# A change to a kernel

A Trainium2 kernel in Tile. Each change is traced through the code before it is run; then its result is given, and at the end why.

## The inputs

From the reference program:

~~~python
D_MODEL = 1024
BATCH = 1
SEQ = 512
DEPTH = 2
DEC_BATCH = 8
DEC_SEQ = 1
PAST_LEN = 4096
PAGE_SIZE = 128
D_INNER = D_MODEL
N_HEADS = 4
HEAD_DIM = D_INNER // N_HEADS
MCONV_W = 4
CCONV_W = 31
CHUNK = 64
N_SPLITS = 7
EPS = 1e-6
kernel_name = "hybrid_mlstm_conformer_conv_decode_step"
_first_inputs = setup_inputs
~~~

The reference program's inputs, by name, type and shape:

~~~text
x_prompt: float32 [1, 512, 1024]
x_sample: float32 [8, 1, 1024]
c_prompt: float32 [1, 1024]
c_sample: float32 [8, 1024]
state_mlstm_C: float32 [2, 8, 4, 256, 256]
state_mlstm_n: float32 [2, 8, 4, 256]
state_mlstm_m: float32 [2, 8, 4]
state_mlstm_conv: float32 [2, 8, 3, 1024]
state_conv: float32 [2, 8, 30, 1024]
w_ada: float32 [2, 1024, 3072]
b_ada: float32 [2, 3072]
norm_w: float32 [2, 1024]
w_in: float32 [2, 1024, 7168]
mconv_w: float32 [2, 4, 1024]
mconv_b: float32 [2, 1024]
w_q: float32 [2, 4, 256, 256]
w_k: float32 [2, 4, 256, 256]
w_v: float32 [2, 4, 256, 256]
w_gate: float32 [2, 3072, 8]
b_gate: float32 [2, 8]
gn_w: float32 [2, 1024]
skip: float32 [2, 1024]
w_br_m: float32 [2, 1024, 1024]
cconv_w: float32 [2, 31, 1024]
cconv_b: float32 [2, 1024]
cln_w: float32 [2, 1024]
cln_b: float32 [2, 1024]
w_br_c: float32 [2, 1024, 1024]
w_out: float32 [2, 1024, 1024]
final_norm_w: float32 [1024]
~~~

## The kernel

This version passes the check below. Parts that the changes do not touch are left out, as marked.

~~~python
from contextlib import ExitStack
import numpy as np
import concourse.bacc as bacc
import concourse.bass as bass
import concourse.tile as tile
from concourse import mybir
from concourse.bass_utils import run_bass_kernel_spmd
from concourse.masks import make_identity
F32 = mybir.dt.float32
F32R = mybir.dt.float32r
I32 = mybir.dt.int32
AF = mybir.ActivationFunctionType
ALU = mybir.AluOpType
AX = mybir.AxisListType
PSUM = bass.MemoryType.PSUM
DRAM = bass.MemoryType.DRAM
L = 2
D = 1024
KT = D // 128
TP = 512
TS = 8
T = TP + TS
HT = T // 2
QT = T // 4
ET = T // 8
H = 4
DH = 256
# ... lines 28 to 32 left out
EPS = 1e-6
NEG = -1e30
NPAIR = 40
RAWB = 2
S8B = 3
WB = 3
T5B = 4
KO = 6
M_SPLIT = 4
F_V = 10
F_QK = 8
F_H = 0
F_GM = 7
F_Z = 7
F_ZL = 0
O_BADA = 0
O_NORM = 24
O_WG = 0
O_MCB = O_WG + 192
O_GN = O_MCB + 8
O_SKIP = O_GN + 8
O_CCB = O_SKIP + 8
O_CLW = O_CCB + 8
O_CLB = O_CLW + 8
O_MCW = O_CLB + 8
O_CCW = O_MCW + KT * W4
NV = O_CCW + KT * W31
PR_GAB = 0
PR_XM = 8
PR_ZM = 12
PR_GMB = 16
PR_ZC = 24
PR_GC = 28
PR_BRC = 32
PR_OUT = 36
def build(nc, tc, ctx, ap):
    def pool(name, bufs=1, **kw):
        return ctx.enter_context(tc.tile_pool(name=name, bufs=bufs, **kw))
    const = pool("const")
    big = pool("big")
    wts = pool("wts")
    s8 = pool("s8")
    tmp = pool("tmp")
    sml = pool("sml")
    psp = pool("psp", space=PSUM)
    dr = pool("dr", space=DRAM)
    v, s, g, te = nc.vector, nc.scalar, nc.gpsimd, nc.tensor
    ident = const.tile([128, 128], F32, name="ident")
    make_identity(nc, ident)
    sel32 = const.tile([128, 32], F32, name="sel32")
    selt = tmp.tile([128, 32], F32, tag="t520", bufs=T5B, name="selt")
# ... lines 84 to 86 left out
    unused = const.tile([128, 1], F32, name="unused")
    v.tensor_reduce(out=unused, in_=sel32[:, 0:S0], op=ALU.add, axis=AX.X)
    ones = const.tile([128, 128], F32, name="ones")
    v.memset(ones, 1.0)
    selg = const.tile([128, 128], F32, name="selg")
# ... lines 92 to 96 left out
    selr = const.tile([128, 16], F32R, name="selr")
# ... lines 98 to 100 left out
    identr = const.tile([128, 128], F32R, name="identr")
    s.copy(identr, ident)
    mneg0 = tmp.tile([128, 128], F32, tag="t520", bufs=T5B, name="mneg0")
    g.memset(mneg0, 0.0)
    g.affine_select(out=mneg0, in_=mneg0, pattern=[[1, 128]], compare_op=ALU.is_ge,
                    fill=NEG, base=0, channel_multiplier=-1)
    mneg = const.tile([128, 128], F32R, name="mneg")
    s.copy(mneg, mneg0)
    mk = const.tile([16, 4], F32, name="mk")
    g.memset(mk, 1.0)
    g.affine_select(out=mk, in_=mk, pattern=[[4, 4]], compare_op=ALU.is_gt, fill=0.0, base=4, channel_multiplier=-1)
    fnw = const.tile([128, KT], F32, name="fnw")
    nc.sync.dma_start(fnw, ap["fnw"])
    zq = const.tile([128, KT * TS * TS + 32], F32, name="zq")
    v.memset(zq, 0.0)
    ur = const.tile([128, TP], F32R, name="ur")
    v.memset(ur.bitcast(F32), 0.0)
    vtok = const.tile([128, V1], F32, name="vtok")
    v.memset(vtok, 1.0)
    def pm(name, tag="m", bufs=3):
        return psp.tile([128, 512], F32, tag=tag, bufs=bufs, name=name)
    HALF = (slice(0, HT), slice(HT, T))
    class Pairs:
        def __init__(self, tag, dt, name):
            self.tiles = [big.tile([128, 2, T], dt, tag=f"{tag}{i}", name=name) for i in range(KT // 2)]
        def __getitem__(self, ix):
            _, k, c = ix
            return self.tiles[k // 2][:, k % 2, c]
        def tail(self, i, n):
            return self.tiles[i][:, :, T - n:T]
    def t520(name):
        return tmp.tile([128, T], F32, tag="t520", bufs=T5B, name=name)
    def rsqrt(vv, shape, tag):
        yi = sml.tile(shape, I32, tag="yi" + tag, bufs=1, name="yi")
        t = sml.tile(shape, F32, tag="yt" + tag, bufs=1, name="yt")
        y = yi.bitcast(F32)
        v.tensor_scalar(out=yi, in0=vv.bitcast(I32), scalar1=-0.5, scalar2=1597463007.0,
                        op0=ALU.mult, op1=ALU.add)
        for _ in range(3):
            v.tensor_tensor(out=t, in0=y, in1=y, op=ALU.mult)
            v.scalar_tensor_tensor(out=t, in0=t, scalar=-0.5, in1=vv, op0=ALU.mult, op1=ALU.mult)
            v.scalar_tensor_tensor(out=y, in0=t, scalar=1.5, in1=y, op0=ALU.add, op1=ALU.mult)
        return y
    def split_w(src, n, w=1024, place=(None, None)):
        out = []
        for i in range(n):
            sl = wts.tile([128, w], F32, tag="raw", bufs=RAWB, name="raw")
# ... lines 148 to 150 left out
            else:
                hi = wts.tile([128, w], F32R, tag="whi", bufs=WB, name="whi")
                lo = wts.tile([128, w], F32R, tag="wlo", bufs=WB, name="wlo")
            s.copy(hi, sl)
            g.tensor_tensor(out=lo, in0=sl, in1=hi.bitcast(F32), op=ALU.subtract)
            out.append((hi, lo))
        return out
    def dense(w, xh, xl, nk, evac, halves=(0, 1)):
        hi, lo = w
        for c in halves:
            p = pm("pd", "d")
            n = 0
            for k in range(nk):
                ws = slice(k * 128, (k + 1) * 128)
                for a, b in ((hi, xh), (hi, xl), (lo, xh)):
                    mm = te.matmul(p[:, 0:HT], a[:, ws], b[:, k, HALF[c]], start=(n == 0), stop=(n == 3 * nk - 1))
                    n += 1
            evac(HALF[c], p[:, 0:HT])
        return mm
    def col_sums(acc, src, first, last):
        for j in range(4):
            te.matmul(acc[32 * j:32 * j + 32, 0:QT], ones[:, 0:32], src[:, j * QT:(j + 1) * QT],
                      start=first, stop=last)
    def col_bcast(src, name):
        ps = []
        for c in range(2):
            p = pm(name)
            for j in range(2):
                te.matmul(p[:, j * QT:(j + 1) * QT],
                          ident[:, 64 * c + 32 * j:64 * c + 32 * j + 1].to_broadcast([128, 128]), src,
                          start=True, stop=True)
            ps.append(p[:, 0:HT])
        return ps
    def sum_sq(x):
        acc = pm("rms")
        for k in range(KT):
            sq = t520("sq")
            if k % 2:
                v.tensor_tensor(out=sq, in0=x[:, k, :], in1=x[:, k, :], op=ALU.mult)
            else:
                s.activation(sq, x[:, k, :], AF.Square)
            col_sums(acc, sq, k == 0, k == KT - 1)
        return acc
    def presum(total, sq, first, cols=slice(0, T)):
        if first:
            g.tensor_copy(total[:, cols], sq[:, cols])
        else:
            g.tensor_tensor(out=total[:, cols], in0=total[:, cols], in1=sq[:, cols], op=ALU.add)
    def rstd_of(acc):
        var = sml.tile([128, QT], F32, tag="var", bufs=1, name="var")
        v.tensor_scalar(out=var, in0=acc[:, 0:QT], scalar1=1.0 / D, scalar2=EPS, op0=ALU.mult, op1=ALU.add)
        return rsqrt(var, [128, QT], "q")
    cT = const.tile([128, KT, 32], F32, name="cT")
    v.memset(cT, 0.0)
    cin = tmp.tile([128, KT, 9], F32, tag="t520", bufs=T5B, name="cin")
    nc.sync.dma_start(cin, ap["cT"])
    s.activation(cT[:, :, 0:9], cin, AF.Silu)
    def dense_pair(w0, w1, xh, xl, evac0, evac1, hook):
        accs = []
        for i, w in enumerate((w0, w1)):
            for c in range(2):
                p = pm("pd", "d") if i == 0 else pm("pd", "cv", 2)
                accs.append((w, c, p, (evac0, evac1)[i]))
        def step(acc, k):
            (hi, lo), c, p, _ = acc
            ws = slice(k * 128, (k + 1) * 128)
            for i, (a, b) in enumerate(((hi, xh), (hi, xl), (lo, xh))):
                te.matmul(p[:, 0:HT], a[:, ws], b[:, k, HALF[c]], start=(k == 0 and i == 0),
                          stop=(k == KT - 1 and i == 2))
        for k in range(KO):
# ... lines 221 to 227 left out
    def ada_start(l):
        avec = sml.tile([128, 32], F32, tag="avec", bufs=2, name="avec")
        nc.sync.dma_start(avec, ap["avec"][l])
        mod = sml.tile([128, 24, 9], F32, tag="mod", bufs=2, name="mod")
        sa = sml.tile([128, KT, 9], F32, tag="sa", bufs=2, name="sa")
        return avec, mod, sa
    def ada_tile(tag):
        if tag in "kv":
            return [big.tile([128, 2, 512], F32, tag=f"{tag}{i}", name="wada") for i in range(4)]
        raw = big.tile([128, 4, 2, 512], F32, tag=tag, name="wada")
        return [raw[:, i] for i in range(4)]
    def ada_half(l, c, raw, kp, eng=nc.sync):
        for i in range(kp, kp + 2):
            eng.dma_start(raw[i], ap["w_ada"][l, c, i])
    def ada_load(l, c, tag):
        raw = ada_tile(tag)
        for kp in range(0, 4, 2):
            ada_half(l, c, raw, kp)
        return raw
    def ada_chunk(l, adas, c, tag, ps=("m", 3)):
        return ada_mul(adas, c, ada_load(l, c, tag), ps)
    def ada_mul(adas, c, raw, ps=("m", 3), stream=False):
        vec, mod, sa = adas
        acc = pm("ada", *ps)
        for n in range(KT):
            k = n if stream else KT - 1 - n
# ... lines 254 to 257 left out
        def tail():
            pt = pm("adat", *ps)
            ks = slice(c * 4, c * 4 + 4)
            for i in range(4):
# ... lines 262 to 271 left out
    def shift_at(k):
        return 4 * (k // 2) + 2 + k % 2
    def pcol(vec, o, k):
        return vec[:, o + k:o + k + 1]
    def split_act(hi, lo, src, eng=None):
        s.copy(hi, src)
        (eng or v).tensor_tensor(out=lo, in0=src, in1=hi.bitcast(F32), op=ALU.subtract)
    def residual(x, xo, mod, m):
        def ev(c, p):
            n = HT if c is HALF[0] else HT - TS
            v.scalar_tensor_tensor(out=x[:, m, c.start:c.start + n], in0=p[:, 0:n], scalar=mod[:, 16 + m, 0:1],
                                   in1=xo[:, c.start:c.start + n], op0=ALU.mult, op1=ALU.add)
            if n < HT:
                ts_ = sml.tile([128, TS], F32, tag="ots", bufs=2, name="ots")
                v.tensor_tensor(out=ts_, in0=p[:, n:HT], in1=mod[:, 16 + m, 1:9], op=ALU.mult)
                ev.last = v.tensor_tensor(out=x[:, m, TP:T], in0=ts_, in1=xo[:, TP:T], op=ALU.add)
        return ev
    def last_out(x, x_src, mod, mh, ml):
        accs = [pm("rmsn"), pm("rmsn")]
        total = s8.tile([128, T], F32, tag="s4", bufs=2, name="total")
        w = {}
        xo = big.tile([128, KT, T], F32, tag="u", name="xo")
# ... lines 294 to 309 left out
        def inv_rms(c):
            var = sml.tile([128, ET], F32, tag="var", bufs=1, name="var")
            v.tensor_scalar(out=var, in0=accs[c][:, 0:ET], scalar1=1.0 / D, scalar2=EPS, op0=ALU.mult, op1=ALU.add)
            return rsqrt(var, [128, ET], "q")
        def spread(r):
            p = pm("frb")
            for j in range(4):
                te.matmul(p[:, j * ET:(j + 1) * ET], ident[:, 32 * j:32 * j + 1].to_broadcast([128, 128]), r,
                          start=True, stop=True)
            rbs = t520("rbs")
            s.copy(rbs[:, 0:HT], p[:, 0:HT])
            return p, rbs
        def write(c, p, rbs, order):
            for k0 in order:
                for k in (k0, k0 + 1):
                    if k < 6:
                        v.tensor_tensor(out=x[:, k, HALF[c]], in0=x[:, k, HALF[c]], in1=p[:, 0:HT], op=ALU.mult)
                    else:
                        g.tensor_tensor(out=x[:, k, HALF[c]], in0=x[:, k, HALF[c]], in1=rbs[:, 0:HT], op=ALU.mult)
                nc.sync.dma_start(ap["o_y"][:, k0:k0 + 2, HALF[c]], x[:, k0:k0 + 2, HALF[c]])
        def place(i):
            if KT - M_SPLIT <= i < KT - 2:
                b = i - (KT - M_SPLIT)
                return tuple(big.tile([128, 2, T], F32R, tag=f"k{2 * b + j}", name="wk").rearrange("p a t -> p (a t)")
                             for j in range(2))
# ... lines 335 to 348 left out
        r = inv_rms(1)
        with tc.issue_after(ev.last.ins):
            write(0, *pr, (4,))
        write(1, *spread(r), (0, 2, 6, 4))
    x = big.tile([128, KT, T], F32, tag="xc", name="x")
# ... lines 354 to 358 left out
    for l in range(L):
# ... lines 360 to 366 left out
            def scale_x(ks):
                for k in ks:
                    for c in range(2):
                        v.tensor_tensor(out=x[:, k, HALF[c]], in0=x[:, k, HALF[c]], in1=rb[c], op=ALU.mult)
            scale_x(range(2))
            ada_mul(adas, 0, raws[0], ("d", 3), True)()
        hh = big.tile([128, KT, T], F32R, tag="hh", name="hh")
        hl = big.tile([128, KT, T], F32R, tag="hl", name="hl")
        def norm_in(k):
            sk = shift_at(k)
            t = t520("hx")
            if l == 0:
                s.activation(hh[:, k, 0:TP], x[:, k, 0:TP], AF.Identity, scale=sa[:, k, 0:1], bias=mod[:, sk, 0:1])
                v.tensor_scalar(out=t[:, 0:TP], in0=x[:, k, 0:TP], scalar1=sa[:, k, 0:1], scalar2=mod[:, sk, 0:1],
                                op0=ALU.mult, op1=ALU.add)
                last = v.tensor_tensor(out=hl[:, k, 0:TP], in0=t[:, 0:TP], in1=hh.bitcast(F32)[:, k, 0:TP],
                                       op=ALU.subtract)
            else:
                for c in range(2):
                    v.scalar_tensor_tensor(out=t[:, HALF[c]], in0=x[:, k, HALF[c]], scalar=sa[:, k, 0:1], in1=rb[c],
                                           op0=ALU.mult, op1=ALU.mult)
                s.activation(hh[:, k, 0:TP], t[:, 0:TP], AF.Identity, bias=mod[:, sk, 0:1])
                last = v.scalar_tensor_tensor(out=hl[:, k, 0:TP], in0=t[:, 0:TP], scalar=mod[:, sk, 0:1],
                                       in1=hh.bitcast(F32)[:, k, 0:TP], op0=ALU.add, op1=ALU.subtract)
            if k % 2 == 1:
                ks = slice(k - 1, k + 1)
                hs = sml.tile([128, 2, TS], F32, tag="hs", bufs=2, name="hs")
# ... lines 394 to 398 left out
                split_act(hh[:, ks, TP:T], hl[:, ks, TP:T], hs)
            return last
        u = None
        def hook(k):
            nonlocal u
            if l == 0 and k % 2 == 1:
                c = (k + 1) // 2
                ada_mul(adas, c, raws[c], stream=True)()
                for i in range(2):
                    norm_in(2 * c + i)
            if k == KO - 1:
                u = big.tile([128, KT, T], F32, tag="u", name="u")
        for k in range(KT if l else 2):
            last = norm_in(k)
        if l == 0:
            with tc.issue_after(last.ins):
                scale_x(range(2, KT))
        filler = []
        def fill(n):
            for _ in range(min(n, len(filler))):
                filler.pop(0)()
        vec = sml.tile([128, NV], F32, tag="vec", bufs=1, name="vec")
        nc.sync.dma_start(vec, ap["vec"][l])
        rows = sml.tile([48, 9], F32, tag="rows", bufs=1, name="rows")
        nc.sync.dma_start(rows, ap["rows"][l])
        def conv31_sample(k):
            us = sml.tile([128, W31, TS], F32, tag="us", bufs=1, name="us")
            nc.sync.dma_start(us[:, 0:W31 - 1], ap["conv"][l, k])
            v.tensor_copy(us[:, W31 - 1], u[:, k, TP:T])
            nc.sync.dma_start(ap["o_conv_s"][l, k], us[:, 1:W31])
            pr = tmp.tile([128, W31, TS], F32, tag="t520", bufs=T5B, name="upr")
            cw = vec[:, O_CCW + k * W31:O_CCW + (k + 1) * W31]
            v.tensor_tensor(out=pr, in0=us, in1=cw.unsqueeze(2).to_broadcast([128, W31, TS]), op=ALU.mult)
            v.tensor_reduce(out=u[:, k, TP:T], in_=pr.rearrange("p w b -> p b w"), op=ALU.add, axis=AX.X)
            v.tensor_scalar(out=u[:, k, TP:T], in0=u[:, k, TP:T], scalar1=pcol(vec, O_CCB, k), scalar2=None,
                            op0=ALU.add)
        def conv31_tasks(k):
            acc = []
            def wcol(sft):
                o = O_CCW + k * W31 + W31 - 1 - sft
                return vec[:, o:o + 1]
            def first():
                acc.extend(psp.tile([128, TP], F32, tag="cv", bufs=2, name="cv") for _ in range(2))
                v.tensor_scalar(out=acc[0], in0=u[:, k, 0:TP], scalar1=wcol(0), scalar2=pcol(vec, O_CCB, k),
                                op0=ALU.mult, op1=ALU.add)
            def second():
                v.memset(acc[1][:, 0:2], 0.0)
                v.tensor_scalar(out=acc[1][:, 2:TP], in0=u[:, k, 0:TP - 2], scalar1=wcol(2), scalar2=None,
                                op0=ALU.mult)
            def tap(a, sft):
                v.scalar_tensor_tensor(out=acc[a][:, sft:TP], in0=u[:, k, 0:TP - sft], scalar=wcol(sft),
                                       in1=acc[a][:, sft:TP], op0=ALU.mult, op1=ALU.add)
            def last():
                o = t520("co")
                v.scalar_tensor_tensor(out=o[:, 1:TP], in0=u[:, k, 0:TP - 1], scalar=wcol(1),
                                       in1=acc[1][:, 1:TP], op0=ALU.mult, op1=ALU.add)
                v.tensor_copy(u[:, k, 0:1], acc[0][:, 0:1])
                v.tensor_tensor(out=u[:, k, 1:TP], in0=acc[0][:, 1:TP], in1=o[:, 1:TP], op=ALU.add)
            return [first, second] + [lambda sft=sft: tap(1 - sft % 2, sft) for sft in range(3, W31)] + [last]
        def gab_b(k, raw=False, w=None):
            wb, wa = w or split_w(ap["wst"][l, PR_GAB + k], 2)
            sg = t520("sg")
            def evb(c, p):
                if raw or w:
                    s.copy(sg[:, c], p)
                    if w and c is HALF[1]:
                        s.activation(sg, sg, AF.Sigmoid)
                else:
                    s.activation(sg[:, c], p, AF.Sigmoid)
            def eva(c, p):
                v.tensor_tensor(out=u[:, k, c], in0=p, in1=sg[:, c], op=ALU.mult)
            def gab_a():
                if w:
                    dense_pair(wb, wa, hh, hl, evb, eva, hook)
                    mm = None
                else:
                    mm = dense(wa, hh, hl, KT, eva)
                nc.sync.dma_start(ap["o_conv_p"][l, :, k], u[:, k, TP - W31 + 1:TP])
                conv31_sample(k)
                filler.extend(conv31_tasks(k))
                return mm
            if not w:
                dense(wb, hh, hl, KT, evb)
                if raw:
                    s.activation(sg, sg, AF.Sigmoid)
            return gab_a
        def gab(k, raw=False, w=None):
            return gab_b(k, raw, w)()
        mtail = sml.tile([128, KT, W4 - 1], F32, tag="mtail", name="mtail")
        def proj(w, src, dst, h, sc):
            for m in range(2):
                wm = tuple(a[:, m * 256:(m + 1) * 256] for a in w)
                if sc is None:
                    dense(wm, src[:, 0], src[:, 1], 2, lambda c, p: s.copy(dst[:, 2 * h + m, c], p))
                else:
                    mm = dense(wm, src[:, 0], src[:, 1], 2,
                               lambda c, p: s.activation(dst[:, 2 * h + m, c], p, AF.Copy, scale=sc))
            return mm if sc is not None else None
        def do_xm(h):
            ws = split_w(ap["wst"][l, PR_XM + h], 2)
            xm = s8.tile([128, 2, T], F32, tag="s4", bufs=2, name="xm")
            xms = s8.tile([128, 2, 2, T], F32R, tag="s8", bufs=S8B, name="xms")
            acs = sml.tile([128, 2, TS], F32, tag="acs", bufs=2, name="acs")
            for j in range(2):
                k = 2 * h + j
                def ev(c, p):
                    s.copy(xm[:, j, c], p)
                    s.copy(xms[:, 0, j, c], p)
                dense(ws[j], hh, hl, KT, ev)
                v.tensor_tensor(out=xms[:, 1, j], in0=xm[:, j], in1=xms.bitcast(F32)[:, 0, j], op=ALU.subtract)
                g.tensor_copy(mtail[:, k, :], xm[:, j, TP - W4 + 1:TP])
                cw = O_MCW + k * W4
                ac = pm("ac")
                s.activation(ac, xm[:, j, 0:TP], AF.Copy, scale=vec[:, cw + 3:cw + 4])
                for sft in range(1, W4):
# ... lines 514 to 517 left out
            xw = sml.tile([128, 2, W4, TS], F32, tag="xw", bufs=2, name="xw")
# ... lines 519 to 521 left out
            xp = sml.tile([128, 2, W4, TS], F32, tag="xp", bufs=2, name="xp")
# ... lines 523 to 528 left out
        def do_v(h, xms):
            proj(split_w(ap["wqkv"][l, h][:, 1024:1536], 1, 512)[0], xms, vv, h, None)
        def do_qk(h):
            w = split_w(ap["wqkv"][l, h][:, 0:1024], 1)[0]
            xcs = s8.tile([128, 2, 2, T], F32R, tag="s8", bufs=S8B, name="xcs")
            for j in range(2):
                k = 2 * h + j
                s.copy(xcs[:, 0, j], xc[:, k, :])
                v.tensor_tensor(out=xcs[:, 1, j], in0=xc[:, k, :], in1=xcs.bitcast(F32)[:, 0, j], op=ALU.subtract)
                g.tensor_scalar(out=xc[:, k, :], in0=xc[:, k, :], scalar1=pcol(vec, O_SKIP, k), scalar2=1.0,
                                op0=ALU.mult, op1=ALU.mult)
            proj(tuple(a[:, 0:512] for a in w), xcs, q, h, None)
            return proj(tuple(a[:, 512:1024] for a in w), xcs, kk, h, DH ** -0.5)
# ... lines 542 to 548 left out
        xc = big.tile([128, KT, T], F32, tag="xc", name="xc")
        q = big.tile([128, KT, T], F32, tag="q", name="q")
# ... lines 551 to 553 left out
        for h in range(H):
            if h + 1 < H:
                xms[h + 1] = do_xm(h + 1)
            else:
                gab(1)
            fill(F_V)
            do_v(h, xms.pop(h))
            mm = do_qk(h)
            fill(F_QK)
        nc.sync.dma_start(ap["o_mconv_p"][l], mtail)
        gsb = t520("gsb")
        mkx = t520("mkx")
        s.copy(mkx[0:16, 0:TP].rearrange("p (b c) -> p b c", b=4), mk.unsqueeze(2).to_broadcast([16, 4, 128]))
        g4 = s8.tile([48, 4, T], F32, tag="s8", bufs=S8B, name="g4")
        gif, ge, gw, logf = (g4[:, i, :] for i in range(4))
        sxt = s8.tile([128, 2 * T], F32, tag="s4", bufs=2, name="sxt")
# ... lines 570 to 572 left out
        srcs = [(t, 2 * h + j) for h in range(H) for t in (2, 0, 1) for j in range(2)]
        pgs = [pm("pg") for _ in HALF]
        with tc.issue_after(mm.ins):
            for r in range(6):
                for n, c in enumerate(HALF):
# ... lines 578 to 582 left out
        for n, c in enumerate(HALF):
            s.copy(gsb[:, c], pgs[n][:, 0:HT])
            pf = pm("pf")
            te.matmul(pf[:, 0:HT], selg, gsb[:, c], start=True, stop=True)
            s.activation(gif[0:48, c], pf[0:48, 0:HT], AF.Identity, bias=rows[:, 0:1])
# ... lines 588 to 590 left out
        v.scalar_tensor_tensor(out=ge[32:48], in0=gw[32:48], scalar=-1.0, in1=ge[32:48],
                               op0=ALU.add, op1=ALU.subtract)
        s.activation(gw[32:48], gw[32:48], AF.Ln)
        v.tensor_tensor(out=gw[32:48], in0=gw[32:48], in1=ge[32:48], op=ALU.subtract)
        v.scalar_tensor_tensor(out=logf[0:16], in0=gif[32:48], scalar=0.0, in1=gw[32:48],
                               op0=ALU.min, op1=ALU.subtract)
        gi = gif[0:16]
        lf = logf[0:16]
        gF = gw[0:16, 0:TP]
        gm = ge[0:16, 0:TP]
        v.tensor_tensor_scan(out=gF, data0=mkx[0:16, 0:TP], data1=lf[:, 0:TP], initial=0.0, op0=ALU.mult, op1=ALU.add)
        v.tensor_tensor_scan(out=gm, data0=lf[:, 0:TP], data1=gi[:, 0:TP], initial=0.0, op0=ALU.add, op1=ALU.max)
        nc.sync.dma_start(ap["o_m_p"][l], gm[0:4, TP - 1:TP])
        v.tensor_tensor(out=st[0:16], in0=gi[:, 0:TP], in1=gF, op=ALU.subtract)
        v.tensor_copy(st[32:48], gm)
        v.tensor_tensor(out=gF, in0=gF, in1=gm, op=ALU.subtract)
        v.tensor_copy(ur[0:16], gF)
        v.tensor_tensor(out=ur[32:48], in0=gF, in1=ur.bitcast(F32)[0:16], op=ALU.subtract)
        lms = sml.tile([16, TS], F32, name="lms")
        mn = sml.tile([16, TS], F32, name="mn")
        v.tensor_tensor(out=lms, in0=lf[:, TP:T], in1=rows[0:16, 1:9], op=ALU.add)
        v.tensor_tensor(out=mn, in0=lms, in1=gi[:, TP:T], op=ALU.max)
        nc.sync.dma_start(ap["o_m_s"][l], mn[0:4])
        sx = sml.tile([16, 3, TS], F32, name="sx")
        v.tensor_tensor(out=sx[:, 0], in0=lms, in1=mn, op=ALU.subtract)
        v.tensor_tensor(out=sx[:, 1], in0=gi[:, TP:T], in1=mn, op=ALU.subtract)
        v.tensor_scalar(out=sx[:, 2], in0=mn, scalar1=-1.0, scalar2=None, op0=ALU.mult)
        s.activation(sx, sx, AF.Exp)
        for hh_ in range(4):
            v.tensor_scalar(out=xe[0:4, :, hh_, S0:32], in0=sx[0:4], scalar1=ident[0:4, hh_:hh_ + 1],
                            scalar2=None, op0=ALU.mult)
        mm = gab(2, raw=True)
        pt = pm("pst")
        with tc.issue_after(mm.ins):
            for b in range(4):
                te.transpose(pt[:, b * 128:(b + 1) * 128], st[:, b * 128:(b + 1) * 128], ident)
        stT = sml.tile([128, 4, 36], F32, name="stT")
        v.tensor_copy(stT, pt.rearrange("p (b r) -> p b r", b=4)[:, :, 0:36])
        en = sml.tile([128, 4, 4], F32, name="en")
        s.activation(en, stT[:, :, 32:36], AF.Exp, scale=-1.0)
        pv_ = pm("pvt")
        for j in range(2):
            for h in range(H):
                te.matmul(pv_[32 * h:32 * h + 32, j * 128:(j + 1) * 128], vv[:, 2 * h + j, T - 32:T], ident,
                          start=True, stop=True)
        prod = tmp.tile([128, KT, 32], F32, tag="t520", bufs=T5B, name="prod")
        for h in range(H):
            v.tensor_tensor(out=prod[:, 2 * h:2 * h + 2], in0=q[:, 2 * h:2 * h + 2, T - 32:T], in1=kk.tail(h, 32),
                            op=ALU.mult)
        for j in range(2):
            for h in range(H):
                te.matmul(pv_[32 * h:32 * h + 32, 256:258], prod[:, 2 * h + j, :], ones[:, 0:2],
                          start=(j == 0), stop=(j == 1))
        v.tensor_copy(vtok[:, 0:DH], pv_[:, 0:DH])
        qk = sml.tile([128, 1], F32, name="qk")
        v.tensor_copy(qk, pv_[:, 256:257])
        vsc = dr.tile([TS, H, V1], F32, name="vsc", tag="vsc", bufs=2)
        for h in range(H):
            nc.sync.dma_start(vsc[:, h, :], vtok[32 * h + S0:32 * h + 32, :])
        zz = zq[:, S0:S0 + KT * TS * TS].rearrange("p (k b c) -> p k b c", k=KT, b=TS)
        zdiag = bass.AP(zz.tensor, zz.offset, [zz.ap[0], [TS * TS, KT], [TS + 1, TS]])
        v.tensor_copy(zdiag, q[:, :, TP:T])
        bc = sml.tile([128, 2, 4, TS], F32, name="bc")
        sp = sml.tile([128, 3], F32, name="sp")
        wsk = sml.tile([128, H, 2, TS], F32, name="wsk")
        def sample_factors():
            psc = pm("psc")
            te.matmul(psc[:, 0:256], ones, xe[:, 0:2].rearrange("p a b c -> p (a b c)"), start=True, stop=True)
            for i in range(3):
                te.matmul(psc[:, 256 + 2 * i:258 + 2 * i], xe[:, i].rearrange("p b c -> p (b c)"), ones[:, 0:2],
                          start=True, stop=True)
            v.tensor_copy(bc, psc[:, 0:256].rearrange("p (a h c) -> p a h c", a=2, h=4)[:, :, :, S0:32])
            v.tensor_copy(sp, psc[:, 256:262].rearrange("p (a r) -> p a r", r=2)[:, :, 0])
            v.tensor_tensor(out=sp[:, 2:3], in0=sp[:, 2:3], in1=unused, op=ALU.add)
            for h in range(H):
                v.tensor_tensor(out=wsk[:, h], in0=kk.tail(h, TS),
                                in1=bc[:, 1, h].unsqueeze(1).to_broadcast([128, 2, TS]), op=ALU.mult)
        qc = sml.tile([128, V1], F32, name="qc")
        def sample(b):
            cb = s8.tile([128, KT, V1], F32, tag="s8", bufs=S8B, name="cb")
            nc.sync.dma_start(cb, ap["C0"][l, b])
            vb = s8.tile([128, H, V1], F32, tag="s4", bufs=2, name="vb")
            nc.sync.dma_start(vb.rearrange("p h c -> p (h c)"),
                              vsc[b].rearrange("h c -> (h c)").partition_broadcast(128))
            p = pm("pqc")
            for j in range(2):
                for h in range(H):
                    k = 2 * h + j
                    o = (k * TS + b) * TS
                    te.matmul(p[32 * h:32 * h + 32, 0:V1], zq[:, o:o + 32], cb[:, k, :],
                              start=(j == 0), stop=(j == 1))
            if b == 0:
                v.tensor_copy(qc, p[:, 0:V1])
            else:
                v.tensor_tensor(out=qc, in0=qc, in1=p[:, 0:V1], op=ALU.add)
            def update():
                for h in range(H):
                    g.tensor_scalar(out=cb[:, 2 * h:2 * h + 2, :], in0=cb[:, 2 * h:2 * h + 2, :],
                                    scalar1=bc[:, 0, h, b:b + 1], scalar2=1.0, op0=ALU.mult, op1=ALU.mult)
                    for j in range(2):
                        v.scalar_tensor_tensor(out=cb[:, 2 * h + j, :], in0=vb[:, h, :], scalar=wsk[:, h, j, b:b + 1],
                                               in1=cb[:, 2 * h + j, :], op0=ALU.mult, op1=ALU.add)
                nc.sync.dma_start(ap["o_C_s"][l, b], cb)
            return update
        NG = 4 * H + 1
        hvs = [q[:, 2 * h:2 * h + 2, :].rearrange("p a c -> p (a c)")[:, 0:4 * V1].rearrange(
            "p (a c) -> p a c", a=4) for h in range(H)]
        mv = sml.tile([128, NG, 2], F32, name="mv")
        dn = sml.tile([128, NG], F32, name="dn")
        scl = sml.tile([128, 2, NG], F32, name="scl")
        def stats(o, src, enx):
            n = src.shape[1]
            for a in range(n):
                bs = sml.tile([128, 6], F32, tag="bst", bufs=2, name="bst")
                v.bn_stats(bs, src[:, a, 0:DH])
                v.bn_aggr(mv[:, o + a], bs)
            den = src[:, :, DH]
            v.scalar_tensor_tensor(out=dn[:, o:o + n], in0=den, scalar=-1.0, in1=enx, op0=ALU.mult, op1=ALU.max)
            v.tensor_tensor(out=dn[:, o:o + n], in0=dn[:, o:o + n], in1=den, op=ALU.max)
        def norm_scales():
            v.tensor_scalar(out=dn, in0=dn, scalar1=1e21, scalar2=EPS ** 0.5, op0=ALU.min, op1=ALU.mult)
            v.tensor_tensor(out=dn, in0=dn, in1=dn, op=ALU.mult)
            v.tensor_tensor(out=dn, in0=dn, in1=mv[:, :, 1], op=ALU.add)
            y = rsqrt(dn, [128, NG], "g")
            v.tensor_copy(scl[:, 0], y)
            v.scalar_tensor_tensor(out=scl[:, 1], in0=mv[:, :, 0], scalar=-1.0, in1=y, op0=ALU.mult, op1=ALU.mult)
        def normalise(o, src):
            for a in range(src.shape[1]):
                g.tensor_scalar(out=src[:, a, 0:DH], in0=src[:, a, 0:DH], scalar1=scl[:, 0, o + a:o + a + 1],
                                scalar2=scl[:, 1, o + a:o + a + 1], op0=ALU.mult, op1=ALU.add)
        NB = [TP - 128 * i for i in range(4)]
        OB = [0, 512, 896, 1152]
        def tok_major(src, h, a):
            p = pm("ptok")
            for b in range(2):
                for j in range(2):
                    o = (b * 2 + j) * 128
                    t0 = (2 * a + b) * 128
                    te.transpose(p[:, o:o + 128], src[:, 2 * h + j, t0:t0 + 128], ident)
            return p
        def mul3(p, first, last, ah, al, bh, bl):
            for n, (a, b) in enumerate(((ah, bh), (ah, bl), (al, bh))):
                te.matmul(p, a, b, start=(first and n == 0), stop=(last and n == 2))
        def mlstm(h):
            hv = hvs[h]
            ws = sml.tile([128, 4], F32, tag="wsl", bufs=2, name="wsl")
            st = {}
            def values():
                v1l = tmp.tile([128, 4, V2], F32R, tag="v1", bufs=1, name="v1l")
                v.memset(v1l[:, :, DH:V2].bitcast(F32), 0.0)
                st["v1l"] = v1l
                p = [tok_major(vv, h, a) for a in range(2)]
                v1h = big.tile([128, 4, V2], F32R, tag=f"v{h}", name="v1h")
                st["v1h"] = v1h
                for a in range(2):
                    pa = p[a].rearrange("p (b c) -> p b c", b=2)
                    vs = v1h[:, 2 * a:2 * a + 2, 0:DH]
                    s.copy(vs, pa)
                    v.tensor_tensor(out=v1l[:, 2 * a:2 * a + 2, 0:DH], in0=pa, in1=vs.bitcast(F32), op=ALU.subtract)
                v.memset(v1h[:, :, DH:V2].bitcast(F32), 1.0)
            def scores():
                Ph = tmp.tile([128, 1280], F32R, tag="Ph", bufs=1, name="Ph")
                Pl = tmp.tile([128, 1280], F32R, tag="Pl", bufs=1, name="Pl")
                st["P"] = Ph, Pl
                for i in range(4):
                    n, t0 = NB[i], 128 * i
                    pu = pm("pu")
                    p = pm("pds")
                    r = 4 * i + h
                    te.matmul(pu[:, 0:n], selr[:, r:r + 1].to_broadcast([128, 128]), ur[:, t0:TP],
                              start=True, stop=False)
                    te.matmul(pu[:, 0:128], identr, mneg, start=False, stop=True)
                    for j in range(2):
                        te.matmul(p[:, 0:n], kk[:, 2 * h + j, t0:t0 + 128], q[:, 2 * h + j, t0:TP],
                                  start=(j == 0), stop=(j == 1))
                    dd = t520("dd")
                    s.activation(dd[:, 0:n], pu[:, 0:n], AF.Exp, bias=stT[:, i, r:r + 1])
                    ps = slice(OB[i], OB[i] + n)
                    v.tensor_copy(ws[:, i:i + 1], dd[:, n - 1:n])
                    v.tensor_tensor(out=dd[:, 0:n], in0=dd[:, 0:n], in1=p[:, 0:n], op=ALU.mult)
                    s.copy(Ph[:, ps], dd[:, 0:n])
                    pl = g.tensor_tensor(out=Pl[:, ps], in0=dd[:, 0:n], in1=Ph[:, ps].bitcast(F32), op=ALU.subtract)
                return pl
            def keys():
                st["kwl"] = []
                p = [tok_major(kk, h, a) for a in range(2)]
                kwh = big.tile([128, 4, DH], F32R, tag=f"k{h}", name="kwh")
                st["kwh"] = kwh
                for a in range(2):
                    kt = tmp.tile([128, 2, DH], F32R, tag="t520", bufs=T5B, name="kw")
                    for b in range(2):
                        i = 2 * a + b
                        pb = p[a][:, b * 256:(b + 1) * 256]
                        s.activation(kwh[:, i, :], pb, AF.Copy, scale=ws[:, i:i + 1])
                        v.scalar_tensor_tensor(out=kt[:, b, :], in0=pb, scalar=ws[:, i:i + 1],
                                               in1=kwh[:, i, :].bitcast(F32), op0=ALU.mult, op1=ALU.subtract)
                        st["kwl"].append(kt[:, b, :])
            def apply():
                Ph, Pl = st["P"]
                for lb in range(4):
                    p = pm("ppv")
                    for i in range(lb + 1):
                        o = OB[i] + (lb - i) * 128
                        mul3(p[:, 0:V2], i == 0, i == lb, Ph[:, o:o + 128], Pl[:, o:o + 128],
                             st["v1h"][:, i, :], st["v1l"][:, i, :])
                    s.copy(hv[:, lb], p[:, 0:V1])
                stats(4 * h, hv, en[:, :, h])
            def memory():
                for j in range(2):
                    p = pm("pcf")
                    js = slice(j * 128, (j + 1) * 128)
                    for i in range(4):
                        mul3(p[:, 0:V2], i == 0, i == 3, st["kwh"][:, i, js], st["kwl"][i][:, js],
                             st["v1h"][:, i, :], st["v1l"][:, i, :])
                    cf = tmp.tile([128, V1], F32, tag="t520", bufs=T5B, name="cf")
                    s.copy(cf, p[:, 0:V1])
                    nc.sync.dma_start(ap["o_C_p"][l, h, :, j], cf)
            return values, scores, keys, apply, memory
        def mlstm_out(h):
            hv = hvs[h]
            for j in range(2):
                pt = pm("pth")
                for a in range(4):
                    te.transpose(pt[:, a * 128:(a + 1) * 128], hv[:, a, j * 128:(j + 1) * 128], ident)
                xs = xc[:, 2 * h + j, 0:TP]
                v.scalar_tensor_tensor(out=xs, in0=pt, scalar=pcol(vec, O_GN, 2 * h + j), in1=xs,
                                       op0=ALU.mult, op1=ALU.add)
        nxt = None
        for h in range(H):
            values, scores, keys, apply, memory = mlstm(h)
            values()
            pl = scores()
            if h == 0:
                sample_factors()
            updates = [sample(2 * h + i) for i in range(2)]
            if nxt:
                nxt()
            apply()
            keys()
            with tc.issue_after(pl.ins):
                updates[0]()
            nxt = gab_b(h + 3, True)
            memory()
            updates[1]()
            fill(F_H)
        s1 = sml.tile([128, 1], F32, name="s1")
        v.tensor_tensor(out=s1, in0=sp[:, 1:2], in1=qk, op=ALU.mult)
        nt = tmp.tile([128, V1], F32, tag="t520", bufs=T5B, name="nt")
        v.tensor_scalar(out=nt, in0=vtok, scalar1=s1, scalar2=None, op0=ALU.mult)
        v.scalar_tensor_tensor(out=nt, in0=qc, scalar=sp[:, 0:1], in1=nt, op0=ALU.mult, op1=ALU.add)
        hn = nt.unsqueeze(1)
        stats(4 * H, hn, sp[:, 2:3])
        norm_scales()
        normalise(4 * H, hn)
        nxt()
        for h in range(H):
            normalise(4 * h, hvs[h])
        for h in range(H):
            mlstm_out(h)
        mm = gab(7)
        pt = pm("pths")
        with tc.issue_after(mm.ins):
            for j in range(2):
                te.transpose(pt[:, j * 128:(j + 1) * 128], hn[:, 0, j * 128:(j + 1) * 128], ident)
        hsm = t520("hsm")[:, 0:KT * TS].rearrange("p (h j b) -> p h j b", h=H, j=2)
        for j in range(2):
            v.tensor_tensor(
                out=hsm[:, :, j, :],
                in0=pt[:, j * 128:(j + 1) * 128].rearrange("p (h c) -> p h c", h=H)[:, :, S0:32],
                in1=vec[:, O_GN:O_GN + 8].rearrange("p (h j) -> p h j", j=2)[:, :, j:j + 1].to_broadcast(
                    [128, H, TS]), op=ALU.mult)
        v.tensor_tensor(out=xc[:, :, TP:T], in0=xc[:, :, TP:T], in1=hsm.rearrange("p h j b -> p (h j) b"),
                        op=ALU.add)
        hmh = big.tile([128, KT, T], F32R, tag="q", name="hmh")
        hml = Pairs("k", F32R, "hml")
        for m0 in range(0, KT, 2):
            ws = split_w(ap["wst"][l, PR_ZM + m0 // 2], 2)
            for j in range(2):
                m = m0 + j
                sz = t520("sz")
                dense(ws[j], hh, hl, KT, lambda c, p: s.activation(sz[:, c], p, AF.Silu))
                v.tensor_tensor(out=xc[:, m, :], in0=xc[:, m, :], in1=sz, op=ALU.mult)
                split_act(hmh[:, m, :], hml[:, m, 0:T], xc[:, m, :])
                fill(F_Z if m < KT - 1 else F_ZL)
        def layer_norm():
            acc = pm("lnm")
            for k in range(KT):
                col_sums(acc, u[:, k, :], k == 0, k == KT - 1)
            mean = sml.tile([128, QT], F32, tag="var", bufs=1, name="mean")
            v.tensor_scalar(out=mean, in0=acc[:, 0:QT], scalar1=1.0 / D, scalar2=None, op0=ALU.mult)
            mb = col_bcast(mean, "mb")
            acc = pm("lnv")
            total = s8.tile([128, T], F32, tag="s4", bufs=2, name="total")
            for k in range(KT):
                for c in range(2):
                    v.tensor_tensor(out=u[:, k, HALF[c]], in0=u[:, k, HALF[c]], in1=mb[c], op=ALU.subtract)
                sq = t520("lsq")
                s.activation(sq, u[:, k, :], AF.Square)
                if k < KT - 1:
                    presum(total, sq, k == 0)
                else:
                    col_sums(acc, total, True, False)
                    col_sums(acc, sq, False, True)
            rb = col_bcast(rstd_of(acc), "lrb")
            for k in range(KT):
                for c in range(2):
                    v.scalar_tensor_tensor(out=u[:, k, HALF[c]], in0=u[:, k, HALF[c]], scalar=pcol(vec, O_CLW, k),
                                           in1=rb[c], op0=ALU.mult, op1=ALU.mult)
                s.activation(u[:, k, :], u[:, k, :], AF.Silu, bias=pcol(vec, O_CLB, k))
        mrg = Pairs("v", F32, "mrg")
        if l + 1 < L:
            adas = ada_start(l + 1)
            raw = ada_load(l + 1, 0, "xc")
        for m in range(KT):
            wg, wb = split_w(ap["wst"][l, PR_GMB + m], 2)
            sg = t520("sgm")
            dense(wg, hh, hl, KT, lambda c, p: s.activation(sg[:, c], p, AF.Sigmoid))
            def ev(c, p):
                i = v.tensor_tensor(out=mrg[:, m, c], in0=p, in1=sg[:, c], op=ALU.mult)
                with tc.issue_after(i.ins):
                    fill(F_GM)
            mm = dense(wb, hmh, hml, KT, ev)
            if l + 1 < L and m == 3:
                with tc.issue_after(mm.ins):
                    tail = ada_mul(adas, 0, raw)
        sgc = Pairs("k", F32, "sgc")
        if l + 1 < L:
            tail()
            tail = ada_chunk(l + 1, adas, 1, "q")
        for m0 in range(0, KT, 2):
            ws = split_w(ap["wst"][l, PR_GC + m0 // 2], 2)
            for j in range(2):
                mm = dense(ws[j], hh, hl, KT, lambda c, p: s.activation(sgc[:, m0 + j, c], p, AF.Sigmoid))
            fill(16)
            if m0 == 2:
                fill(1000)
                with tc.issue_after(mm.ins):
                    layer_norm()
        if l + 1 < L:
            tail()
        zh = big.tile([128, KT, T], F32R, tag="xc", name="zh")
        zl = big.tile([128, KT, T], F32R, tag="q", name="zl")
        for m0 in range(0, KT, 2):
            ws = split_w(ap["wst"][l, PR_ZC + m0 // 2], 2)
            for j in range(2):
                m = m0 + j
                sz = t520("szc")
                dense(ws[j], hh, hl, KT, lambda c, p: s.activation(sz[:, c], p, AF.Silu))
                v.tensor_tensor(out=u[:, m, :], in0=u[:, m, :], in1=sz, op=ALU.mult)
                split_act(zh[:, m, :], zl[:, m, :], u[:, m, :])
        if l + 1 < L:
            raws = [(2, ada_load(l + 1, 2, "u"))]
        mh = big.tile([128, KT, T], F32R, tag="hh", name="mh")
        ml = big.tile([128, KT, T], F32R, tag="hl", name="ml")
        for m0 in range(0, KT, 2):
            ws = split_w(ap["wst"][l, PR_BRC + m0 // 2], 2)
            for j in range(2):
                m = m0 + j
                t = t520("yc")
                dense(ws[j], zh, zl, KT,
                      lambda c, p: v.tensor_tensor(out=t[:, c], in0=p, in1=sgc[:, m, c], op=ALU.mult))
                v.tensor_tensor(out=mrg[:, m, 0:T], in0=mrg[:, m, 0:T], in1=t, op=ALU.add)
                split_act(mh[:, m, :], ml[:, m, :], mrg[:, m, 0:T])
        x = big.tile([128, KT, T], F32, tag="xc", name="xr")
        if l + 1 < L:
            xd = dr.tile([128, KT, T], F32, name="xd")
        if l + 1 == L:
            last_out(x, x_src, mod, mh, ml)
            break
        acc = pm("rmsn")
        total = s8.tile([128, T], F32, tag="s4", bufs=2, name="total")
        for m0 in range(0, KT, 2):
            ws = split_w(ap["wst"][l, PR_OUT + m0 // 2], 2)
            for j in range(2):
                m = m0 + j
                xo = t520("xo")
                nc.sync.dma_start(xo, x_src[:, m, :])
                mm = dense(ws[j], mh, ml, KT, residual(x, xo, mod, m))
                sq = t520("sqo")
                s.activation(sq, x[:, m, :], AF.Square)
                if m < KT - 1:
                    presum(total, sq, m == 0)
                else:
                    col_sums(acc, total, True, False)
                    col_sums(acc, sq, False, True)
                if m in (0, 2, 4):
                    raws.append(((3, 4, 5)[m // 2], ada_tile("qkv"[m // 2])))
                if m < 6:
                    for i in range(2):
                        v.tensor_copy(raws[-1][1][m % 2 * 2 + i][:, 0, 0:1], x[:, m, T - 1:T])
                    ada_half(l + 1, *raws[-1], m % 2 * 2, s)
                s.dma_start(xd[:, m, :], x[:, m, :])
        with tc.issue_after(mm.ins):
            for tail in [ada_mul(adas, *raws.pop(0)) for _ in range(2)]:
                tail()
            gtails = [ada_mul(adas, *raws.pop(0))]
        x_src = xd
OUTS = {
    "o_y": (128, KT, T),
    "o_C_p": (L, H, 128, 2, V1),
    "o_m_p": (L, H, 1),
    "o_mconv_p": (L, 128, KT, W4 - 1),
    "o_conv_p": (L, 128, KT, W31 - 1),
    "o_C_s": (L, TS, 128, KT, V1),
    "o_m_s": (L, H, TS),
    "o_mconv_s": (L, H, 128, 2, W4 - 1, TS),
    "o_conv_s": (L, KT, 128, W31 - 1, TS),
}
def lay_out(i):
    i = {k: np.asarray(a) for k, a in i.items()}
    c = np.ascontiguousarray
    def feat(a):
        return c(np.moveaxis(a.reshape(a.shape[:-1] + (KT, 128)), -1, 0))
    def vecs(a):
        return np.moveaxis(a.reshape(L, -1, 128), 2, 1)
    def blocks(w):
        n = w.shape[2] // 128
        return np.transpose(w.reshape(L, KT, 128, n, 128), (0, 3, 2, 1, 4)).reshape(L, n, 128, 1024)
    x = np.concatenate([i["x_prompt"][0], i["x_sample"][:, 0]], axis=0)
    cc = np.concatenate([i["c_prompt"], i["c_sample"]], axis=0)
    win = blocks(i["w_in"])
    xm, zm, ga, gb, zc, gm, gc = [win[:, 8 * n:8 * n + 8] for n in range(7)]
    brm, brc, out = (blocks(i[n]) for n in ("w_br_m", "w_br_c", "w_out"))
    def inter(a, b):
        return np.stack([a, b], axis=2).reshape(L, 16, 128, 1024)
    st = np.concatenate([inter(gb, ga), xm, zm, inter(gm, brm), zc, gc, brc, out], axis=1)
    st = np.transpose(st.reshape(L, NPAIR, 2, 128, 1024), (0, 1, 3, 2, 4)).reshape(L, NPAIR, 128, 2048)
    wqkv = np.stack([i["w_q"], i["w_k"], i["w_v"]], axis=2)
    wqkv = wqkv.reshape(L, H, 3, 2, 128, 2, 128)
    wqkv = np.transpose(wqkv, (0, 1, 4, 2, 5, 3, 6)).reshape(L, H, 128, 1536)
    def order(a):
        shift, scale, gate = np.split(a, 3, axis=-1)
        lead = a.shape[:-1]
        ss = np.stack([scale.reshape(lead + (4, 256)), shift.reshape(lead + (4, 256))], axis=-2)
        return np.concatenate([ss.reshape(lead + (2 * D,)), gate], axis=-1)
# ... lines 1026 to 1028 left out
    def taps(a, w):
        return np.transpose(a.reshape(L, w, KT, 128), (0, 3, 2, 1)).reshape(L, 128, KT * w)
    avec = np.concatenate([vecs(order(i["b_ada"])), vecs(i["norm_w"])], axis=2)
    vec = np.concatenate([wg, vecs(i["mconv_b"]), vecs(i["gn_w"]),
                          vecs(i["skip"]), vecs(i["cconv_b"]), vecs(i["cln_w"]), vecs(i["cln_b"]),
                          taps(i["mconv_w"], W4), taps(i["cconv_w"], W31)], axis=2)
    rows = np.zeros((L, 48, 9), np.float32)
    rows[:, 0:16, 0] = np.tile(i["b_gate"][:, 0:4], (1, 4))
    rows[:, 32:48, 0] = np.tile(i["b_gate"][:, 4:8], (1, 4))
    rows[:, 0:16, 1:9] = np.tile(np.swapaxes(i["state_mlstm_m"], 1, 2), (1, 4, 1))
# ... lines 1039 to 1046 left out
def take_out(r):
    y = np.transpose(r["o_y"], (2, 1, 0)).reshape(T, D)
    cp = np.swapaxes(r["o_C_p"], 2, 3).reshape(L, 1, H, DH, V1)
    cs = np.transpose(r["o_C_s"].reshape(L, TS, 128, H, 2, V1), (0, 1, 3, 4, 2, 5)).reshape(L, TS, H, DH, V1)
    mcp = np.transpose(r["o_mconv_p"], (0, 3, 2, 1)).reshape(L, 1, W4 - 1, D)
    ccp = np.transpose(r["o_conv_p"], (0, 3, 2, 1)).reshape(L, 1, W31 - 1, D)
    mcs = np.transpose(r["o_mconv_s"], (0, 5, 4, 1, 3, 2)).reshape(L, TS, W4 - 1, D)
    ccs = np.transpose(r["o_conv_s"], (0, 4, 3, 1, 2)).reshape(L, TS, W31 - 1, D)
    outs = (y[None, 0:TP], y[TP:T, None],
            cp[..., 0:DH], cp[..., DH], r["o_m_p"].reshape(L, 1, H), mcp, ccp,
            cs[..., 0:DH], cs[..., DH], np.swapaxes(r["o_m_s"], 1, 2), mcs, ccs)
    return tuple(np.ascontiguousarray(o) for o in outs)
def kernel(**inputs):
    arrays = lay_out(inputs)
    nc = bacc.Bacc("TRN2", target_bir_lowering=False, num_devices=1, dynamic_dma_scratch_size=1024)
    ap = {n: nc.dram_tensor(n, a.shape, mybir.dt.from_np(a.dtype), kind="ExternalInput").ap()
          for n, a in arrays.items()}
    for n, shape in OUTS.items():
        ap[n] = nc.dram_tensor(n, shape, F32, kind="ExternalOutput").ap()
    with tile.TileContext(nc, schedule_with_timeline_sim=True) as tc, ExitStack() as ctx:
        build(nc, tc, ctx, ap)
    r = run_bass_kernel_spmd(nc, [arrays], core_ids=[0])
    return take_out(r.results[0])
~~~

## The check

Each version is built for the chip and then run in the instruction-level simulator with its race detector on. The run must end, and the outputs must be finite and agree with the reference within bounds. A version can fail by a data race, a semaphore race, a deadlock, NaN or inf, wrong values, a read of memory that it has not written, or a refusal by the build. The simulator fills memory that was never written with NaN and refuses most reads of bytes that still belong to an earlier tile. Tile gives a tile its slot at its first write; tiles of one tag take their slots in the order in which the code first writes them, while other ready work may be reordered; a deadlock over slots is found when the kernel is built. The race detector takes semaphore waits and drains, with what follows from them, as order. Queue order serves between TensorE's matmuls and transposes, except in the row-tile case below; on another engine it does not order a compute instruction's write after an earlier compute instruction's read, whatever the distance. It also counts as data races, when nothing orders them, two engines on one PSUM bank and 32-partition quadrant, reads included; two matmuls from different row tiles of one tiling mode into one bank and quadrant; and two Pool instructions in which different Q7 cores both read or both write the same 16 partitions, the cores being counted from each operand's start partition. A wait on an engine's compute instruction covers its earlier compute instructions. Most reads of SBUF or PSUM bytes last written under another tensor's name are refused, padding included.

## Change 1, to the kernel above

~~~diff
--- before.py
+++ after.py
@@ -782,13 +782,14 @@
                         i = 2 * a + b
                         pb = p[a][:, b * 256:(b + 1) * 256]
                         s.activation(kwh[:, i, :], pb, AF.Copy, scale=ws[:, i:i + 1])
-                        v.scalar_tensor_tensor(out=kt[:, b, :], in0=pb, scalar=ws[:, i:i + 1],
-                                               in1=kwh[:, i, :].bitcast(F32), op0=ALU.mult, op1=ALU.subtract)
+                        last = v.scalar_tensor_tensor(out=kt[:, b, :], in0=pb, scalar=ws[:, i:i + 1],
+                                                      in1=kwh[:, i, :].bitcast(F32), op0=ALU.mult, op1=ALU.subtract)
                         st["kwl"].append(kt[:, b, :])
+                return last
             def apply():
                 Ph, Pl = st["P"]
                 for lb in range(4):
-                    p = pm("ppv")
+                    p = pm("ppv", "cv", 2)
                     for i in range(lb + 1):
                         o = OB[i] + (lb - i) * 128
                         mul3(p[:, 0:V2], i == 0, i == lb, Ph[:, o:o + 128], Pl[:, o:o + 128],
@@ -825,14 +826,13 @@
             updates = [sample(2 * h + i) for i in range(2)]
             if nxt:
                 nxt()
+            kw = keys()
             apply()
-            keys()
-            with tc.issue_after(pl.ins):
+            with tc.issue_after(pl.ins), tc.issue_after(kw.ins):
                 updates[0]()
+                updates[1]()
             nxt = gab_b(h + 3, True)
             memory()
-            updates[1]()
-            fill(F_H)
         s1 = sml.tile([128, 1], F32, name="s1")
         v.tensor_tensor(out=s1, in0=sp[:, 1:2], in1=qk, op=ALU.mult)
         nt = tmp.tile([128, V1], F32, tag="t520", bufs=T5B, name="nt")
~~~

### Trace

1. The hunks in order.
 - `keys()`: binds the `v.scalar_tensor_tensor` result to `last` and returns it. Same operands, same `t520` and `k{h}` tiles.
 - `apply()`: `pm("ppv")` becomes `pm("ppv", "cv", 2)`. Four PSUM tiles per head move from tag `m` (3 slots) to tag `cv` (2 slots).
 - Head loop: `keys()` now precedes `apply()`. `updates[0]()` and `updates[1]()` both sit under two `issue_after` blocks, before `gab_b` and `memory()`. `fill(F_H)` is removed.

2. `keys()` return value. The last trip is a=1, b=1, so `last` is the fourth VectorE instruction. It is local to `keys` and does not touch the `last` function inside `conv31_tasks`. The outer name `kw` in the loop collides with nothing used later. The operands are unchanged: one PSUM input `pb`, one SBUF input `kwh`. No new legality question arises.

3. `keys()` before `apply()`. `keys` reads `ws`, written in `scores()` by `v.tensor_copy(ws[:, i:i + 1], dd[:, n - 1:n])`, and `kk`, not yet overwritten because `kwh` takes tag `k{h}` only after the `tok_major` reads. `apply` reads `st["P"]`, `v1h` and `v1l`, made by `values` and `scores`. Neither consumes the other's output, so the swap by itself keeps the data right.

4. The two `issue_after` blocks. `pl` is a GpSimd instruction and `kw` a VectorE one. `update` traces `g.tensor_scalar` and `v.scalar_tensor_tensor`, so each gets an edge to an instruction emitted earlier. Neither `pl` nor `kw` depends on `update`. `updates[1]` uses `cb` and `vb` already loaded in `sample`, and `bc`, `wsk` from `sample_factors`. No backward edge is formed here.

5. `fill(F_H)` removed. `F_H = 0`, so `min(0, len(filler))` is 0 and nothing was ever popped there. No task moves. It does mean that throughout the head loop the filler stands still, which matters for the next question.

6. Who owns the two `cv` slots when `apply` first asks for one? `conv31_tasks` has `first`, `second`, 28 taps (`range(3, W31)`, with 31 taps in `CCONV_W`) and `last`: 31 tasks. `first` extends `acc` with two tiles of tag `cv`; `first` writes `acc[0]`, `second` writes `acc[1]`, and `last` reads both. So a column in progress holds both slots.

7. Counting the filler. `u` is created only in `hook`, which is passed only to `dense_pair`, reached only by `gab` with `w`. Column 0 must therefore be started in left-out lines before the loop; columns 1, 2, 3 to 6 and 7 are printed. Its 31 tasks are popped as follows.
 - h=0: `fill(10)`, `fill(8)`, leaving 13.
 - h=1: `fill(10)` leaves 3, `fill(8)` leaves 0.
 - h=2: nothing to pop.
 - h=3: `gab(1)` adds 31; `fill(F_V)` pops 10 and `fill(F_QK)` pops 8, leaving 13.
 The 18 popped are `first`, `second` and 16 taps; the rest are 12 taps and `last` of column 1. Any pops hidden in `do_xm` fall before h=3 and can touch only column 0, so they do not change the 13.

8. After that, `gab(2, raw=True)` appends 31 more, and no printed line pops until `fill(F_Z if m < KT - 1 else F_ZL)` in the `hmh` loop. A few lines of the gate section are left out; nothing printed suggests a fill there. On entry to the head loop, column 1's `acc[0]` and `acc[1]` occupy both `cv` slots, each written and still due to be read.

9. Can the remaining tasks be hoisted ahead to free the slots? The 12 taps depend only on `u[:, 1]`, `vec` and `acc`, so the scheduler may run them early. `last` is different: `o = t520("co")` is its first write of a `t520` tile. Tiles of one tag are first written in code order. Column 1's `last` is the 13th pop: `fill(7)` after m=0, then the sixth of `fill(7)` after m=1. Ahead of that `co` in `t520` order stand `nt`, `hsm` and two `sz` tiles.

10. What does `hsm` need? It is first written by `v.tensor_tensor(out=hsm[:, :, j, :], in0=pt...)`, with `pt` filled by `te.transpose(..., hn[:, 0, ...])`. `hn` is normalised by `normalise(4 * H, hn)` using `scl`, made by `norm_scales()`. That reads all of `dn` and `mv`, which `stats(4 * h, hv, en[:, :, h])` writes inside `apply` for every head.
 `stats` reads `hv`, copied by `s.copy(hv[:, lb], p[:, 0:V1])` from `ppv`.

11. Closing the loop at h=0, lb=0: `ppv` needs a `cv` slot; both belong to column 1; they are released only after `last`; `last` must write `co`; `co` must follow `hsm`; `hsm` needs `apply` of all heads, the first of which is this `ppv`. Every link is a data dependence, a slot release or the tag's code order. No reordering on an engine breaks it. In the earlier form `ppv` took tag `m`, whose tiles have no reader parked in the filler, so the same parked column was harmless.

12. Remaining places, briefly. The `ppv` shape stays [128, 512] fp32, one bank, and total PSUM is still 3 + 3 + 2 = 8 banks. Each `ppv` group starts with `i == 0` and `n == 0`, so accumulation would be right if a slot came. The two `kw` tiles of `keys` stay live until `memory()`; `apply` asks for no `t520`, so they add no second cycle.

13. Weighing. Data flow, operands and issue edges hold. The slot cycle of step 11 is certain on every schedule given the printed pops, and it arises while the build allocates slots, before any simulation. The one reservation is the left-out gate lines, which would have to drain column 1 entirely. The forecast is a deadlock over the `cv` slots, found at build time.

Verdict before the run: it deadlocks (chance of passing: 4 in 100).

### Result

The version deadlocked.

~~~text
DeadlockException: Deadlock detected!
Tile v1l_2372 (needed by I-2373, InstMemset from kernel.py::740) is waiting for a slot of tag 'v1' of pool 'tmp' (bufs=1); all of that tag's slots are held by v1l_2066.
Tile vec_7779 (needed by I-7780, InstDMACopy from kernel.py::421) is waiting for a slot of tag 'vec' (without tag= or offset=, a tile's tag is its name) of pool 'sml' (bufs=1); all of that tag's slots are held by vec_290.
Tile wada_6551 (needed by I-6552, InstDMACopy from kernel.py::241) is waiting for a slot of tag 'u' of pool 'big' (bufs=1); all of that tag's slots are held by u_465.
Tile wada_4292 (needed by I-4293, InstDMACopy from kernel.py::241) is waiting for a slot of tag 'xc' of pool 'big' (bufs=1); all of that tag's slots are held by xc_551.
Tile v1h_2739 (needed by I-2744, InstMemset from kernel.py::750) is waiting for a slot of tag 'v2' of pool 'big' (bufs=1); all of that tag's slots are held by vv_559.
Tile xw_8504 (needed by I-8505, InstDMACopy from kernel.py::519) is waiting for a slot of tag 'xw' (without tag= or offset=, a tile's tag is its name) of pool 'sml' (bufs=2); all of that tag's slots are held by xw_8072, xw_8220.
Tile v1h_3094 (needed by I-3099, InstMemset from kernel.py::750) is waiting for a slot of tag 'v3' of pool 'big' (bufs=1); all of that tag's slots are held by vv_560.
Tile us_2876 (needed by I-2877, InstDMACopy from kernel.py::426) is waiting for a slot of tag 'us' (without tag= or offset=, a tile's tag is its name) of pool 'sml' (bufs=1); all of that tag's slots are held by us_2521.
Tile ppv_2195 (needed by I-2196, InstMatmult from kernel.py::733) is waiting for a slot of tag 'cv' of pool 'psp' (bufs=2); all of that tag's slots are held by cv_1661, cv_1662.
Tile vb_2797 (needed by I-2798, InstDMACopy from kernel.py::673) is waiting for a slot of tag 's4' of pool 's8' (bufs=2); all of that tag's slots are held by vb_2442, vb_2456.
[cut]
~~~

## Trying a fix

Steps 6 to 11 found this fault: `ppv_2195`, needed by I-2196 at kernel.py::733, waits for tag `cv` (bufs=2), held by `cv_1661` and `cv_1662`, column 1's accumulators. The repair must finish column 1 before the head loop and before `gab(2, raw=True)` queues column 2. The message is cut.

~~~diff
--- before.py
+++ after.py
@@ -620,4 +620,5 @@
             v.tensor_scalar(out=xe[0:4, :, hh_, S0:32], in0=sx[0:4], scalar1=ident[0:4, hh_:hh_ + 1],
                             scalar2=None, op0=ALU.mult)
+        fill(len(filler))
         mm = gab(2, raw=True)
         pt = pm("pst")
~~~

The drain puts column 1's `last`, with its `co` tile, ahead of `nt` and `hsm`, so both `cv` slots free without any head. Columns 2 to 5 are queued but start only after the loop, so `ppv` meets no parked accumulator. At the peak, two `kw`, one `sg` and two `cf` tiles fit five `t520` slots. The update order adds no visible cycle. A second slot cycle through left-out lines is the remaining risk, and looks small. Chance of passing: 87 in 100.

The patched version passed the check.

The pass confirms that draining the queued tasks before `gab(2, raw=True)` ends the deadlock; it was not run on a chip. It cures the fault and gives up the later spreading of column 1's last tasks. Giving `ppv` another tag would also do. "must finish column 1 before" `gab(2, raw=True)` is false: `fill(13)` after it would do. "fit five `t520` slots" is false: `T5B = 4`, so those five tiles cannot be live together.

## Why change 1 failed

The deciding rule is that a slot comes free only after every accessor of its tile, a queued task included, while tiles of one tag keep the code's order of first writes. The second half is in the check's terms; the first is how Tile releases tiles. Before the change `ppv` used tag `m`, none of whose printed users leaves a reader in the filler, so a parked column held nothing that `apply` needed.

On a chip. The build stops while the instructions are being ordered, so no program exists and nothing reaches a chip.

The trace in hindsight. Steps 6 to 11 decided it, and the counts 31, 18 and 13 hold on recounting.

Step 5 is false in "throughout the head loop the filler stands still": nothing is popped, but `nxt()` runs inside the loop for columns 3, 4 and 5, and each call adds 31 tasks, 93 in all. This does not touch the cycle.

Steps 7 and 8 rested on left-out lines: column 0's start, `do_xm` and the gate section. The message settles the reservation about the gate lines, since both slots were still held. The pass of the patched version, which only drains the queue, shows that queued tasks kept them held; that the holders are column 1's follows from the count, not from a name. The `t520` link of step 9 is not shown in the printed part of the message.

To carry over. When a tile moves to another tag, list that tag's holders at that point, including tiles whose last reader sits in a deferred task queue. Then check whether that reader must wait for the new tile's consumers, through its data or through the slot of a tile that it writes.
